# A change to a kernel

A Trainium2 kernel in Tile. Each change is traced through the code before it is run; then its result is given, and at the end why.

## The inputs

From the reference program:

~~~python
D_MODEL = 1024
BATCH = 1
SEQ = 512
DEPTH = 1
CHUNK = 64
SG_BLOCK = 128
A_WIDTH = 1024
A_GROUPS = 8
A_GROUP_DIM = A_WIDTH // A_GROUPS
B_WIDTH = 1024
B_GROUPS = 8
CONV_WIDTH = 3
D_FF = 4 * D_MODEL
N_BRANCHES = 2
EPS = 1e-6
IN_COLS = 2 * A_WIDTH + 3 * B_WIDTH + N_BRANCHES * D_MODEL
Q_BLOCK = 128
SB_HEAD_DIM = 64
SB_HEADS = (D_MODEL // 2) // SB_HEAD_DIM
SB_WIDTH = SB_HEADS * SB_HEAD_DIM
GLA_HEADS = 4
GLA_DV = (D_MODEL // 2) // GLA_HEADS
GLA_DK = GLA_DV // 2
GLA_VWIDTH = GLA_HEADS * GLA_DV
GLA_KWIDTH = GLA_HEADS * GLA_DK
GLA_GATE_RANK = 16
GLA_TAU = 16.0
MIX_WIDTH = SB_WIDTH + GLA_VWIDTH
D_FF_2 = 2816
N_MOD = 6
IN_SPLITS = (SB_WIDTH, SB_WIDTH, SB_WIDTH,
             GLA_KWIDTH, GLA_KWIDTH, GLA_VWIDTH,
             GLA_VWIDTH, GLA_GATE_RANK)
IN_WIDTH = sum(IN_SPLITS)
_drawn_inputs = setup_inputs
def setup_inputs(seed=0):
    out = dict(first_inputs(seed))
    for name, value in second_inputs(seed + 1).items():
        if name != "x":
            out[name + "_2"] = value
    return out
def setup_inputs(seed=0):
    import zlib
    import numpy as np
    out = dict(_drawn_inputs(seed))
    spreads = {}
    factors = {'b_gate': 8.0,
     'g_norm1_2': 2.686,
     'g_gla_out_2': 6.492,
     'g_norm2_2': 3.897,
     'b_conv_2': 8.0,
     'g_final_2': 2.878}
    for name, (base, spread) in spreads.items():
        noise = np.random.default_rng([zlib.crc32(name.encode()), seed]).standard_normal(out[name].shape)
        drawn = base * np.exp(spread * noise) if base else spread * noise
        out[name] = __import__('jax').numpy.asarray(drawn.astype(out[name].dtype))
    for name, factor in factors.items():
        out[name] = (out[name] * factor).astype(out[name].dtype)
    return out
~~~

## The kernel

This version passes the check below.

~~~python
from contextlib import ExitStack
import numpy as np
import concourse.bass as bass
import concourse.tile as tile
from concourse import masks, mybir
from concourse._compat import with_exitstack
F32 = mybir.dt.float32
F32R = mybir.dt.float32r
BF16 = mybir.dt.bfloat16
AF = mybir.ActivationFunctionType
ALU = mybir.AluOpType
T = 512
HT = 256
KT = 8
EPS = 1e-6
NEG = -1e30
SLOTS = 41
HALVES = (slice(0, HT), slice(HT, T))
VECS = [
    ("norm_mix_g", 8), ("b_gate", 16), ("norm_v_g", 8), ("conv_w", 24), ("norm_ff_g", 8),
    ("norm_final_g", 8), ("b_ada_2", 48), ("g_norm1_2", 8), ("b_fg2_2", 2),
    ("g_gla_out_2", 4), ("g_norm2_2", 8), ("w_conv_2", 132), ("b_conv_2", 44), ("g_final_2", 8),
]
VOFF = {}
_o = 0
for _n, _c in VECS:
    VOFF[_n] = _o
    _o += _c
NV = _o
class Slots:
    def __init__(self, pool, prefix, n):
        self.pool = pool
        self.avail = [f"{prefix}{i}" for i in range(n)]
        self.tag = {}
    def take(self, shape, dt, name):
        tag = self.avail.pop(0)
        t = self.pool.tile(list(shape), dt, tag=tag, name=name)
        self.tag[id(t)] = (tag, t)
        return t
    def give(self, *tiles):
        for t in tiles:
            self.avail.append(self.tag.pop(id(t))[0])
class Stream:
    def __init__(self, k, items, ahead_dma=4, ahead_split=4, reserve=5):
        self.k = k
        self.items = items
        self.ahead_dma = ahead_dma
        self.ahead_split = ahead_split
        self.reserve = reserve
        self.raw = {}
        self.half = []
        self.parts = {}
        self.n_dma = 0
        self.n_split = 0
        self.pos = 0
    def _dma(self):
        kind, ap, info = self.items[self.n_dma]
        t = self.k.slots.take([128, ap.shape[-1]], F32, "raw")
        self.k.nc.sync.dma_start(out=t, in_=ap)
        self.raw[self.n_dma] = t
        self.n_dma += 1
    def _high(self):
        while True:
            i = self.n_split
            kind, ap, info = self.items[i]
            while self.n_dma <= i:
                self._dma()
            raw = self.raw.pop(i)
            k = self.k
            self.n_split += 1
            if kind == "w":
                break
            k.ada_piece(raw, info)
            k.slots.give(raw)
        n = ap.shape[-1]
        hi = k.slots.take([128, n], F32R, "hi")
        lo = k.slots.take([128, n], F32R, "lo")
        k.nc.scalar.activation(out=hi, in_=raw, func=AF.Copy)
        self.half.append((i, raw, hi, lo))
    def _low(self):
        i, raw, hi, lo = self.half.pop(0)
        self.k.nc.vector.tensor_tensor(out=lo, in0=raw, in1=hi.bitcast(F32), op=ALU.subtract)
        self.parts[i] = (hi, lo)
        self.k.slots.give(raw)
    def load_ahead(self, n=None):
        while (
            self.n_dma < min(self.n_split + (n or self.ahead_dma), len(self.items))
            and len(self.k.slots.avail) > self.reserve
        ):
            self._dma()
    def work_ahead(self):
        while len(self.parts) < self.ahead_split:
            if self.n_split < len(self.items) and len(self.k.slots.avail) >= self.reserve + 2:
                self._high()
                self.load_ahead()
                if len(self.half) > 1:
                    self._low()
            else:
                break
    def next(self):
        i = self.pos
        while self.items[i][0] != "w":
            i += 1
        while i not in self.parts:
            if not self.half:
                self._high()
            self._low()
        self.pos = i + 1
        w = self.parts.pop(i)
        self.load_ahead()
        self.work_ahead()
        return w
    def done(self, w):
        self.k.slots.give(*w)
        self.load_ahead()
class Kern:
    def __init__(self, ctx, tc, d, out):
        self.tc = tc
        self.nc = tc.nc
        self.d = d
        self.out = out
        P = lambda name, bufs, **kw: ctx.enter_context(tc.tile_pool(name=name, bufs=bufs, **kw))
        self.const = P("const", 1)
        self.tp = P("tp", 8)
        self.sp = P("sp", 2)
        self.slots = Slots(P("slots", 1), "s", SLOTS)
        self.banks = Slots(P("ps", 1, space=bass.MemoryType.PSUM), "b", 8)
        self.now = 0
        self.seq = 0
        self.due = []
    def at(self, delay, fn, late=0):
        self.seq += 1
        self.due.append((self.now + delay, late, self.seq, fn))
    def tick(self):
        self.now += 1
        while True:
            ready = [e for e in self.due if e[0] <= self.now]
            if not ready:
                return
            e = min(ready, key=lambda e: e[:3])
            self.due.remove(e)
            e[3]()
    def drain(self):
        while self.due:
            self.tick()
    def tmp(self, n=T):
        t = self.tp.tile([128, T], F32, tag="tmp", name="tmp")
        return t if n == T else t[:, 0:n]
    def bank(self):
        return self.banks.take([128, T], F32, "mm")
    def pf(self, *ps):
        self.banks.give(*ps)
    def pair(self, dt=F32R, name="act"):
        return self.slots.take([128, 2, T], dt, name)
    def v(self, name, k):
        o = VOFF[name] + k
        return self.vec[:, o:o + 1]
    def split_act(self, src, dst, t=slice(0, T)):
        nc = self.nc
        nc.scalar.activation(out=dst[:, 0, t], in_=src, func=AF.Copy)
        nc.vector.tensor_tensor(
            out=dst[:, 1, t], in0=src, in1=dst[:, 0, t].bitcast(F32), op=ALU.subtract
        )
    def gemm(self, acts, ps, w, t=slice(0, T), ks=None, first=True, last=True):
        nc = self.nc
        hi, lo = w
        ks = list(range(len(acts))) if ks is None else ks
        full = t.stop - t.start == T
        for n, k in enumerate(ks):
            c = slice(k * 128, (k + 1) * 128)
            a = acts[k]
            st = first and n == 0
            en = last and n == len(ks) - 1
            nc.tensor.matmul(out=ps, lhsT=hi[:, c], rhs=a[:, 0, t], start=st, stop=False)
            nc.tensor.matmul(out=ps, lhsT=hi[:, c], rhs=a[:, 1, t], start=False, stop=False)
            nc.tensor.matmul(out=ps, lhsT=lo[:, c], rhs=a[:, 0, t], start=False, stop=en)
            if full and n == 3 and len(ks) > 4:
                self.tick()
    def proj(self, acts):
        w = self.stream.next()
        ps = self.bank()
        self.gemm(acts, ps, w)
        self.stream.done(w)
        return ps
    def proj_halves(self, acts, n, consume, whole=False):
        W, PS = [], []
        for hf in range(2):
            for i in range(n):
                if hf == 0:
                    W.append(self.stream.next())
                if whole:
                    if hf == 0:
                        PS.append(self.bank())
                    ps = PS[i]
                else:
                    ps = self.bank()
                self.gemm(acts, ps[:, HALVES[hf]], W[i], t=HALVES[hf])
                if hf == 1:
                    self.stream.done(W[i])
                if not whole:
                    consume(i, hf, ps)
                elif hf == 1:
                    consume(i, ps)
                self.tick()
    def proj_n(self, acts, ncol, consume):
        nc = self.nc
        for c in range(ncol):
            W = []
            for hf in range(2):
                banks = [self.bank() for _ in range(2)]
                for kp in range(4):
                    if hf == 0:
                        W.append(self.stream.next())
                    hi, lo = W[kp]
                    for kk in range(2):
                        k = kp * 2 + kk
                        a = acts[k]
                        cs = slice(kk * 512, (kk + 1) * 512)
                        for j in range(2):
                            t = slice(hf * HT + j * 128, hf * HT + (j + 1) * 128)
                            b = banks[j]
                            nc.tensor.matmul(out=b, lhsT=a[:, 0, t], rhs=hi[:, cs], start=(k == 0), stop=False)
                            nc.tensor.matmul(out=b, lhsT=a[:, 0, t], rhs=lo[:, cs], start=False, stop=False)
                            nc.tensor.matmul(out=b, lhsT=a[:, 1, t], rhs=hi[:, cs], start=False, stop=(k == KT - 1))
                    if hf == 1:
                        self.stream.done(W[kp])
                    if kp < 3:
                        self.tick()
                consume(c, hf, banks)
                self.pf(*banks)
                self.tick()
    def acc_new(self, n):
        both = self.slots.take([128, 2, T], F32, "acc")
        self.acc_tile = both
        self.accs = [both[:, i, :] for i in range(n)]
    def sq_acc(self, src, first, t=slice(0, T), gain=None, last=False):
        nc = self.nc
        for acc, g in zip(self.accs, [1.0, gain]):
            if first:
                nc.scalar.activation(out=acc[:, t], in_=src, func=AF.Square, scale=g)
            else:
                s = self.tmp(t.stop - t.start)
                nc.scalar.activation(out=s, in_=src, func=AF.Square, scale=g)
                eng = nc.vector if last else nc.gpsimd
                eng.tensor_tensor(out=acc[:, t], in0=acc[:, t], in1=s, op=ALU.add)
    def token_sums(self, accs, blocks):
        nc = self.nc
        ps = self.bank()
        o = 0
        for a in accs:
            for j in blocks:
                nc.tensor.matmul(
                    out=ps[:, o:o + 1], lhsT=a[:, j * 128:(j + 1) * 128], rhs=self.ones, start=True, stop=True
                )
                o += 1
        return ps
    def small(self, n, name):
        return self.sp.tile([128, n], F32, tag=name, name=name)
    def power(self, src, n, width):
        nc = self.nc
        ms = self.small(n, "ms")
        nc.vector.tensor_scalar(out=ms, in0=src, scalar1=1.0 / width, scalar2=EPS, op0=ALU.mult, op1=ALU.add)
        r = self.small(n, "rs")
        nc.gpsimd.tensor_tensor(out=r, in0=ms, in1=self.mhalf.to_broadcast([128, n]), op=ALU.pow)
        return r
    def bcast(self, cols):
        nc = self.nc
        ps = self.bank()
        for j, c in enumerate(cols):
            nc.tensor.matmul(
                out=ps[:, j * 128:(j + 1) * 128], lhsT=c.to_broadcast([128, 128]),
                rhs=self.ident, start=True, stop=True,
            )
        return ps
    def rstd_cols(self, hf):
        sums = self.token_sums(self.accs[:1], (2 * hf, 2 * hf + 1))
        r = self.power(sums[:, 0:2], 2, 1024)
        self.pf(sums)
        return [r[:, 0:1], r[:, 1:2]]
    def scaled(self, H, hf, cols, gain, bias):
        nc = self.nc
        rb = self.bcast(cols)
        t = HALVES[hf]
        low = []
        for k in range(KT):
            s = self.tmp(HT)
            nc.vector.scalar_tensor_tensor(
                out=s, in0=self.X[:, k, t], scalar=gain(k), in1=rb[:, 0:HT], op0=ALU.mult, op1=ALU.mult
            )
            if len(H) <= k:
                H.append(self.pair())
            h = H[k]
            b = bias(k)
            nc.scalar.activation(out=h[:, 0, t], in_=s, func=AF.Identity, bias=b)
            low.append((h, s, b))
            if k >= 2:
                self.low_part(t, *low.pop(0))
        for e in low:
            self.low_part(t, *e)
        self.pf(rb)
    def low_part(self, t, h, s, b):
        self.nc.vector.scalar_tensor_tensor(
            out=h[:, 1, t], in0=s, scalar=b, in1=h[:, 0, t].bitcast(F32), op0=ALU.add, op1=ALU.subtract
        )
    def ada_piece(self, raw, n):
        nc = self.nc
        junk = self.tp.tile([128, 1024], F32, tag="junk", name="junk", bufs=1)
        nc.vector.tensor_tensor_reduce(
            out=junk, in0=raw, in1=self.csilu, op0=ALU.mult, op1=ALU.add, scale=1.0, scalar=0.0,
            accum_out=self.mod[:, n:n + 1],
        )
        if n % 8 == 7:
            self.at(1, lambda: self.ada_end(n // 8))
    def ada_end(self, j):
        nc = self.nc
        vec = lambda name, j=0: self.vec[:, VOFF[name] + j * 8:VOFF[name] + j * 8 + 8]
        dst = self.mod[:, j * 8:(j + 1) * 8]
        nc.vector.tensor_tensor(out=dst, in0=dst, in1=vec("b_ada_2", j), op=ALU.add)
        if j in (2, 5):
            nc.vector.tensor_scalar_add(dst, dst, 1.0)
        if j in (1, 4):
            nc.vector.scalar_tensor_tensor(
                out=dst, in0=dst, scalar=1.0, in1=vec("g_norm1_2" if j == 1 else "g_norm2_2"),
                op0=ALU.add, op1=ALU.mult,
            )
        if j == 1:
            nc.vector.tensor_tensor(out=dst, in0=dst, in1=vec("norm_final_g"), op=ALU.mult)
        if j == 5:
            self.slots.give(self.csilu)
    def m(self, j, k):
        return self.mod[:, j * 8 + k:j * 8 + k + 1]
    def setup(self):
        nc, d, c = self.nc, self.d, self.const
        self.vec = c.tile([128, NV], F32, name="vec")
        self.X = c.tile([128, KT, T], F32, name="x")
        nc.scalar.dma_start(out=self.vec, in_=d["vec"])
        for hf in range(2):
            for g in range(2):
                nc.sync.dma_start(out=self.X[:, 4 * g:4 * g + 4, HALVES[hf]], in_=d["x"][hf, g])
            if hf == 0:
                self.stream.load_ahead(2)
        self.stream.load_ahead()
        self.ones = c.tile([128, 1], F32, name="ones")
        nc.gpsimd.memset(self.ones, 1.0)
        self.mhalf = c.tile([128, 1], F32, name="mhalf")
        nc.gpsimd.memset(self.mhalf, -0.5)
        self.ident = c.tile([128, 128], F32, name="ident")
        masks.make_identity(nc, self.ident)
        self.identb = c.tile([128, 128], BF16, name="identb")
        nc.gpsimd.tensor_copy(out=self.identb, in_=self.ident)
        mk = self.tmp(128)
        nc.gpsimd.memset(mk, 0.0)
        nc.gpsimd.affine_select(
            out=mk, in_=mk, pattern=[[-1, 128]], compare_op=ALU.is_gt, fill=NEG, base=0, channel_multiplier=1
        )
        self.maskb = c.tile([128, 128], BF16, name="maskb")
        nc.gpsimd.tensor_copy(out=self.maskb, in_=mk)
        self.fg2 = c.tile([16, 256], F32, name="fg2")
        self.mod = c.tile([128, 48], F32, name="mod")
    def late_setup(self):
        nc, d = self.nc, self.d
        self.csilu = self.slots.take([128, 1024], F32, "csilu")
        nc.gpsimd.dma_start(out=self.csilu, in_=d["c"].rearrange("o n -> (o n)").partition_broadcast(128))
        self.wst = self.slots.take([128, 8, 128], F32, "wst")
        nc.gpsimd.dma_start(out=self.wst, in_=d["wst"])
        self.bsb = self.slots.take([128, 8, 128], F32, "bsb")
        nc.gpsimd.dma_start(
            out=self.bsb,
            in_=d["bs"].rearrange("g i -> (g i)").partition_broadcast(128).rearrange("p (g i) -> p g i", i=128),
        )
        nc.gpsimd.dma_start(out=self.fg2, in_=d["fg2"])
        nc.gpsimd.memset(self.wst[64:128, :, 0:64], 0.0)
    def block1(self):
        nc = self.nc
        X = self.X
        XG = [self.pair() for _ in range(KT)]
        g = lambda k: self.v("norm_mix_g", k)
        def gained(hf):
            t = HALVES[hf]
            for k in range(KT):
                x = X[:, k, t]
                nc.scalar.activation(out=XG[k][:, 0, t], in_=x, func=AF.Copy, scale=g(k))
                nc.vector.scalar_tensor_tensor(
                    out=XG[k][:, 1, t], in0=x, scalar=g(k), in1=XG[k][:, 0, t].bitcast(F32),
                    op0=ALU.mult, op1=ALU.subtract,
                )
        R = []
        def sums(hf):
            t = HALVES[hf]
            for k in range(KT):
                self.sq_acc(X[:, k, t], k == 0, t, last=True)
            self.at(2, lambda: R.extend(self.rstd_cols(hf)))
        H = []
        def whole():
            rb = self.bcast(R)
            for k in range(KT):
                self.at(k + 1, lambda k=k: h_tile(k, rb))
        def h_tile(k, rb):
            s = self.tmp()
            nc.vector.scalar_tensor_tensor(
                out=s, in0=X[:, k, :], scalar=g(k), in1=rb, op0=ALU.mult, op1=ALU.mult
            )
            h = self.pair()
            self.split_act(s, h)
            H.append(h)
            if k == KT - 1:
                self.pf(rb)
                self.slots.give(self.acc_tile)
        self.acc_new(1)
        gained(0)
        self.at(1, lambda: gained(1))
        self.at(1, lambda: sums(0))
        self.at(4, lambda: sums(1))
        self.at(8, self.late_setup)
        self.at(8, whole)
        V = {}
        vts = [self.slots.take([128, 2, T], F32, "vg") for _ in range(4)]
        ss = self.small(8, "ss")
        def v_out(c, hf, banks):
            for j in range(2):
                n = hf * 2 + j
                t = vts[n][:, c, :]
                nc.scalar.activation(out=t, in_=banks[j], func=AF.Gelu, scale=R[n])
                junk = self.tmp()
                nc.scalar.activation(out=junk, in_=t, func=AF.Square, accum_out=ss[:, c * 4 + n:c * 4 + n + 1])
                V[n, c] = t
        self.proj_n(XG, 2, v_out)
        self.slots.give(*XG)
        nc.scalar.activation(out=self.csilu, in_=self.csilu, func=AF.Silu)
        U = {}
        def emit_u(g):
            ps = self.proj(H)
            t = self.tmp()
            nc.scalar.activation(out=t, in_=ps, func=AF.Gelu)
            self.pf(ps)
            U[g] = t
        def vnorm():
            s4 = self.small(4, "s4")
            nc.vector.tensor_tensor(out=s4, in0=ss[:, 0:4], in1=ss[:, 4:8], op=ALU.add)
            rs = self.power(s4, 4, 1024)
            for c in range(2):
                for j in range(4):
                    nc.vector.tensor_scalar_mul(V[j, c], V[j, c], rs[:, j:j + 1])
        A = []
        def emit_gate(g):
            ps = self.bank()
            c, o = divmod(g, 4)
            for n in range(4):
                nc.tensor.matmul(
                    out=ps[:, n * 128:(n + 1) * 128], lhsT=V[n, c][:, o * 128:(o + 1) * 128],
                    rhs=self.wst[:, g, :], start=True, stop=True,
                )
            t = self.tmp()
            nc.vector.scalar_tensor_tensor(
                out=t.rearrange("p (n i) -> p n i", i=128), in0=ps.rearrange("p (n i) -> p n i", i=128),
                scalar=self.v("norm_v_g", g),
                in1=self.bsb[:, g, :].unsqueeze(1).to_broadcast([128, 4, 128]), op0=ALU.mult, op1=ALU.add,
            )
            self.pf(ps)
            nc.vector.tensor_tensor(out=t, in0=t, in1=U.pop(g), op=ALU.mult)
            a = self.pair()
            self.split_act(t, a)
            A.append(a)
        vnorm()
        emit_u(0)
        self.tick()
        emit_u(1)
        self.tick()
        for g in range(8):
            emit_gate(g)
            if g + 2 < 8:
                emit_u(g + 2)
                self.tick()
        self.slots.give(self.wst, self.bsb, *vts)
        def gated(inp, bias):
            ps = self.proj(H)
            s = self.tmp()
            nc.scalar.activation(out=s, in_=ps, func=AF.Sigmoid, bias=bias)
            self.pf(ps)
            self.tick()
            return s, self.proj(inp)
        D, dts = [], []
        for i in range(8):
            s, ps = gated(A, self.v("b_gate", i))
            if i % 2 == 0:
                dts.append(self.pair(F32, "da"))
            t = dts[-1][:, i % 2, :]
            nc.vector.tensor_tensor(out=t, in0=s, in1=ps, op=ALU.mult)
            self.pf(ps)
            D.append(t)
            self.tick()
        self.slots.give(*A)
        Cc = []
        for i in range(8):
            ps = self.proj(H)
            cg = self.tmp()
            nc.scalar.activation(out=cg, in_=ps, func=AF.Copy)
            self.pf(ps)
            self.tick()
            ps = self.proj(H)
            z = self.tmp()
            nc.vector.tensor_tensor(out=z, in0=cg, in1=ps, op=ALU.mult)
            self.pf(ps)
            y = self.tmp()
            nc.vector.tensor_scalar_mul(y, z, self.v("conv_w", 16 + i))
            for j in (1, 0):
                n = 2 - j
                nc.vector.scalar_tensor_tensor(
                    out=y[:, n:T], in0=z[:, 0:T - n], scalar=self.v("conv_w", j * 8 + i), in1=y[:, n:T],
                    op0=ALU.mult, op1=ALU.add,
                )
            self.tick()
            ps = self.proj(H)
            nc.vector.tensor_tensor(out=y, in0=y, in1=ps, op=ALU.mult)
            self.pf(ps)
            c = self.pair()
            self.split_act(y, c)
            Cc.append(c)
            self.tick()
        M = []
        for i in range(8):
            s, ps = gated(Cc, self.v("b_gate", 8 + i))
            nc.vector.tensor_tensor(out=s, in0=s, in1=ps, op=ALU.mult)
            self.pf(ps)
            nc.vector.tensor_tensor(out=s, in0=s, in1=D[i], op=ALU.add)
            if i % 2:
                self.slots.give(dts[i // 2])
            m = self.pair()
            self.split_act(s, m)
            M.append(m)
            self.tick()
        self.slots.give(*H, *Cc)
        XG = []
        self.acc_new(1)
        for i in range(8):
            ps = self.proj(M)
            x = X[:, i, :]
            nc.vector.tensor_tensor(out=x, in0=x, in1=ps, op=ALU.add)
            self.pf(ps)
            g = self.v("norm_ff_g", i)
            a = self.pair()
            nc.scalar.activation(out=a[:, 0, :], in_=x, func=AF.Copy, scale=g)
            nc.vector.scalar_tensor_tensor(
                out=a[:, 1, :], in0=x, scalar=g, in1=a[:, 0, :].bitcast(F32), op0=ALU.mult, op1=ALU.subtract
            )
            XG.append(a)
            self.sq_acc(x, i == 0)
            self.tick()
        self.slots.give(*M)
        r2 = self.slots.take([128, T], F32, "r2")
        def ff_scale():
            sums = self.token_sums(self.accs, range(4))
            ms = self.small(4, "ms")
            nc.vector.tensor_scalar(
                out=ms, in0=sums[:, 0:4], scalar1=1.0 / 1024, scalar2=EPS, op0=ALU.mult, op1=ALU.add
            )
            self.pf(sums)
            nc.vector.reciprocal(out=ms, in_=ms)
            self.slots.give(self.acc_tile)
            def put():
                rb = self.bcast([ms[:, j:j + 1] for j in range(4)])
                nc.vector.tensor_copy(out=r2, in_=rb)
                self.pf(rb)
            self.at(2, put)
        self.at(2, ff_scale)
        for grp in range(4):
            Z = []
            for f in range(8):
                ps = self.proj(XG)
                t = self.tmp()
                nc.scalar.activation(out=t, in_=ps, func=AF.Relu)
                nc.vector.tensor_tensor(out=t, in0=t, in1=ps, op=ALU.mult)
                self.pf(ps)
                z = self.pair()
                self.split_act(t, z)
                Z.append(z)
                self.tick()
            def add(i, ps, t=slice(0, T)):
                s = self.tmp(t.stop - t.start)
                nc.vector.tensor_tensor(out=s, in0=ps[:, t], in1=r2[:, t], op=ALU.mult)
                self.pf(ps)
                x = X[:, i, t]
                nc.vector.tensor_tensor(out=x, in0=x, in1=s, op=ALU.add)
            if grp < 3:
                for i in range(8):
                    add(i, self.proj(Z))
                    self.tick()
                self.slots.give(*Z)
        self.slots.give(*XG)
        self.acc_new(2)
        for i in range(3):
            add(i, self.proj(Z))
            self.sq_acc(X[:, i, :], i == 0, gain=self.v("norm_final_g", i))
            self.tick()
        H2 = []
        def add_half(n, hf, ps):
            i = 3 + n
            t = HALVES[hf]
            add(i, ps, t)
            self.sq_acc(X[:, i, t], False, t, self.v("norm_final_g", i))
            if n == 4:
                self.at(2 - hf, lambda: self.between_blocks(H2, hf))
        self.proj_halves(Z, 5, add_half)
        self.slots.give(*Z, r2)
        return H2
    def between_blocks(self, H, hf):
        nc = self.nc
        sums = self.token_sums(self.accs, (2 * hf, 2 * hf + 1))
        ms = self.small(4, "ms8")
        nc.vector.tensor_scalar(
            out=ms[:, 0:2], in0=sums[:, 0:2], scalar1=1.0 / 1024, scalar2=EPS, op0=ALU.mult, op1=ALU.add
        )
        nc.vector.tensor_scalar_mul(ms[:, 2:4], sums[:, 2:4], 1.0 / 1024)
        self.pf(sums)
        r = self.small(6, "r6")
        mh = self.mhalf.to_broadcast([128, 2])
        nc.gpsimd.tensor_tensor(out=r[:, 0:2], in0=ms[:, 0:2], in1=mh, op=ALU.pow)
        nc.vector.reciprocal(out=ms[:, 0:2], in_=ms[:, 0:2])
        nc.vector.tensor_tensor(out=ms[:, 2:4], in0=ms[:, 2:4], in1=ms[:, 0:2], op=ALU.mult)
        nc.vector.tensor_scalar_add(ms[:, 2:4], ms[:, 2:4], EPS)
        nc.gpsimd.tensor_tensor(out=r[:, 2:4], in0=ms[:, 2:4], in1=mh, op=ALU.pow)
        nc.vector.tensor_tensor(out=r[:, 4:6], in0=r[:, 0:2], in1=r[:, 2:4], op=ALU.mult)
        def put():
            self.scaled(H, hf, [r[:, 4:5], r[:, 5:6]], lambda k: self.m(1, k), lambda k: self.m(0, k))
            self.at(12, own)
        def own():
            rb = self.bcast([r[:, 0:1], r[:, 1:2]])
            for k in range(KT):
                x = self.X[:, k, HALVES[hf]]
                nc.vector.scalar_tensor_tensor(
                    out=x, in0=x, scalar=self.v("norm_final_g", k), in1=rb[:, 0:HT], op0=ALU.mult, op1=ALU.mult
                )
            self.pf(rb)
        self.at(1, put)
        if hf == 1:
            self.slots.give(self.acc_tile)
    def att_start(self):
        self.att = [(p, qb) for p in range(4) for qb in range(4)]
        self.at(1, self.att_next)
    def att_next(self):
        if not self.att:
            return
        if self.att[0][0] not in self.QK:
            self.at(1, self.att_next)
            return
        p, qb = self.att.pop(0)
        nc = self.nc
        qk = self.QK[p]
        nk = (qb + 1) * 128
        Z = [self.bank() for _ in range(2)]
        for h in range(2):
            s = slice(h * 64, h * 64 + 64)
            nc.tensor.matmul(
                out=Z[h][:, 0:nk], lhsT=qk[s, 0, qb * 128:nk], rhs=qk[s, 1, 0:nk], start=True, stop=False
            )
            nc.tensor.matmul(
                out=Z[h][:, nk - 128:nk], lhsT=self.identb, rhs=self.maskb, start=False, stop=True
            )
        if qb == 3:
            self.slots.give(qk)
        at = self.pair(F32, "att")
        a = [at[:, h, 0:nk] for h in range(2)]
        z = [Z[h][:, 0:nk] for h in range(2)]
        for h in range(2):
            nc.scalar.activation(out=a[h], in_=z[h], func=AF.Abs)
        for h in range(2):
            nc.scalar.activation(out=a[h], in_=a[h], func=AF.Exp, scale=-1.0)
        for h in range(2):
            nc.scalar.activation(out=a[h], in_=a[h], func=AF.Ln, bias=1.0)
        def logs():
            ct = self.pair(F32, "cum")
            c = ct[:, :, 0:nk]
            for h in range(2):
                nc.vector.scalar_tensor_tensor(out=a[h], in0=z[h], scalar=0.0, in1=a[h], op0=ALU.max, op1=ALU.add)
            for h in range(2):
                nc.vector.tensor_tensor_scan(
                    out=c[:, h, ::-1], data0=self.ones.to_broadcast([128, nk]), data1=a[h][:, ::-1],
                    initial=0.0, op0=ALU.mult, op1=ALU.add,
                )
            for h in range(2):
                nc.vector.tensor_tensor(out=c[:, h, :], in0=z[h], in1=c[:, h, :], op=ALU.subtract)
                self.pf(Z[h])
            self.slots.give(at)
            self.at(1, lambda: weights(ct, c))
        def weights(ct, c):
            nc.scalar.activation(out=c, in_=c, func=AF.Exp)
            self.at(0, self.att_next)
            self.at(1, lambda: turn(ct, c), 1)
        def turn(ct, c):
            W = []
            for h in range(2):
                tr = self.bank()
                for b in range(qb + 1):
                    nc.tensor.transpose(tr[:, b * 128:(b + 1) * 128], c[:, h, b * 128:(b + 1) * 128], self.ident)
                w = self.tmp()
                if h == 0:
                    nc.vector.tensor_copy(out=w[:, 0:nk], in_=tr[:, 0:nk])
                else:
                    nc.scalar.activation(out=w[:, 0:nk], in_=tr[:, 0:nk], func=AF.Copy)
                self.pf(tr)
                W.append(w)
            self.slots.give(ct)
            self.at(1, lambda: pv(W))
        def pv(W):
            if qb == 0:
                self.pv = self.bank()
            for h in range(2):
                for b in range(qb + 1):
                    nc.tensor.matmul(
                        out=self.pv[h * 64:h * 64 + 64, qb * 128:(qb + 1) * 128],
                        lhsT=self.SV[b][:, p * 128 + h * 64:p * 128 + h * 64 + 64],
                        rhs=W[h][:, b * 128:(b + 1) * 128], start=(b == 0), stop=(b == qb),
                    )
            if qb == 3:
                m = self.pair()
                self.split_act(self.pv, m)
                self.pf(self.pv)
                self.MIX[p] = m
        self.at(1, logs)
    def block2(self, H):
        nc = self.nc
        X = self.X
        self.QK, self.MIX = {}, {}
        svt = [self.pair(F32, "sv") for _ in range(2)]
        self.SV = [svt[j // 2][:, j % 2, :] for j in range(4)]
        def put(dst):
            def f(c, hf, banks):
                for j in range(2):
                    (nc.scalar.copy if j else nc.vector.tensor_copy)(out=dst[hf * 2 + j], in_=banks[j])
            return f
        self.proj_n(H, 1, put(self.SV))
        nc.scalar.preload_act_table_set("natural_log_exp_and_others")
        def emit_qk(p):
            t = self.pair(F32, "qk")
            for i in range(2):
                ps = self.proj(H)
                if i == 0:
                    nc.vector.tensor_scalar_mul(t[:, 0, :], ps, 0.125)
                else:
                    nc.scalar.copy(out=t[:, 1, :], in_=ps)
                    self.QK[p] = t
                self.pf(ps)
                self.tick()
        emit_qk(0)
        self.att_start()
        ps = self.proj(H)
        gf = self.tmp()
        nc.vector.tensor_copy(out=gf[0:16, :], in_=ps[0:16, :])
        self.pf(ps)
        reset = self.slots.take([128, T], F32, "reset")
        nc.gpsimd.memset(reset, 1.0)
        nc.gpsimd.memset(reset.rearrange("p (c t) -> p c t", t=64)[:, :, 0:1], 0.0)
        cum = self.pair(F32, "gcum")
        dec = self.sp.tile([128, 2, 8], F32, tag="dec", name="dec")
        def gate1(i):
            ps = self.bank()
            nc.tensor.matmul(out=ps, lhsT=self.fg2[:, i * 128:(i + 1) * 128], rhs=gf[0:16, :], start=True, stop=True)
            b = self.v("b_fg2_2", i)
            y = self.tmp()
            a = cum[:, i, :]
            nc.vector.tensor_scalar(out=y, in0=ps, scalar1=b, scalar2=0.0, op0=ALU.add, op1=ALU.min)
            nc.scalar.activation(out=a, in_=ps, func=AF.Abs, bias=b)
            self.pf(ps)
            nc.scalar.activation(out=a, in_=a, func=AF.Exp, scale=-1.0)
            nc.scalar.activation(out=a, in_=a, func=AF.Ln, bias=1.0)
            self.at(1, lambda: gate2(i, y))
        def gate2(i, y):
            cu = cum[:, i, :]
            nc.vector.tensor_tensor(out=y, in0=y, in1=cu, op=ALU.subtract)
            nc.vector.tensor_tensor_scan(
                out=cu, data0=reset, data1=y, initial=0.0, op0=ALU.mult, op1=ALU.add
            )
            c3 = cu.rearrange("p (c t) -> p c t", t=64)
            nc.scalar.activation(out=dec[:, i, :].unsqueeze(2), in_=c3[:, :, 63:64], func=AF.Exp, scale=1.0 / 16)
            y3 = y.rearrange("p (c t) -> p c t", t=64)
            nc.vector.tensor_tensor(
                out=y3, in0=c3[:, :, 63:64].to_broadcast([128, 8, 64]), in1=c3, op=ALU.subtract
            )
            nc.scalar.activation(out=cu, in_=y, func=AF.Exp, scale=1.0 / 16)
            if i == 1:
                self.slots.give(reset)
        self.at(2, lambda: gate1(0))
        self.at(3, lambda: gate1(1))
        self.tick()
        emit_qk(1)
        kn = self.pair(F32, "kn")
        def turn_k(i):
            tr = self.bank()
            for b in range(4):
                nc.tensor.transpose(tr[:, b * 128:(b + 1) * 128], cum[:, i, b * 128:(b + 1) * 128], self.ident)
            nc.scalar.copy(out=kn[:, i, :], in_=tr)
            self.pf(tr)
            if i == 1:
                self.slots.give(cum)
        for i in range(2):
            ps = self.proj(H)
            kd = cum[:, i, :]
            nc.vector.tensor_tensor(out=kd, in0=kd, in1=ps, op=ALU.mult)
            self.pf(ps)
            self.at(2, lambda i=i: turn_k(i))
            self.tick()
        emit_qk(2)
        emit_qk(3)
        gvt = [self.pair(F32, "gv") for _ in range(2)]
        GV = [gvt[j // 2][:, j % 2, :] for j in range(4)]
        self.proj_n(H, 1, put(GV))
        S = [self.slots.take([128, 8, 128], F32, "state") for _ in range(2)]
        def states(i, par, banks):
            b_ = self.bank()
            banks.append(b_)
            s = slice(par * 64, par * 64 + 64)
            for b in range(4):
                for h in range(2):
                    nc.tensor.matmul(
                        out=b_[h * 64:h * 64 + 64, b * 128:(b + 1) * 128],
                        lhsT=kn[s, i, b * 128 + h * 64:b * 128 + h * 64 + 64],
                        rhs=GV[b][s, (i * 2 + h) * 128:(i * 2 + h + 1) * 128], start=True, stop=True,
                    )
            if par == 0:
                self.at(1, lambda: states(i, 1, banks))
                return
            for c in range(8):
                src = banks[c % 2][:, (c // 2) * 128:(c // 2 + 1) * 128]
                if c == 0:
                    nc.vector.tensor_copy(out=S[i][:, c, :], in_=src)
                else:
                    nc.vector.scalar_tensor_tensor(
                        out=S[i][:, c, :], in0=S[i][:, c - 1, :], scalar=dec[:, i, c:c + 1], in1=src,
                        op0=ALU.mult, op1=ALU.add,
                    )
            self.pf(*banks)
            if i == 1:
                self.slots.give(kn, *gvt)
        gq = self.pair(F32, "gq")
        self.at(1, lambda: states(0, 0, []))
        self.at(3, lambda: states(1, 0, []))
        O = []
        SQ = []
        def outs(hd):
            i, h = divmod(hd, 2)
            if h == 0:
                O.append(self.pair(F32, "o"))
                SQ.append(self.pair(F32, "sq"))
            s = slice(h * 64, h * 64 + 64)
            ps = self.bank()
            for c in range(8):
                nc.tensor.matmul(
                    out=ps[:, c * 64:(c + 1) * 64], lhsT=S[i][s, c, :], rhs=gq[s, i, c * 64:(c + 1) * 64],
                    start=True, stop=True,
                )
            nc.vector.tensor_copy(out=O[i][:, h, :], in_=ps)
            nc.scalar.activation(out=SQ[i][:, h, :], in_=ps, func=AF.Square)
            self.pf(ps)
            if hd == 3:
                self.slots.give(gq, *S)
                self.at(2, norm1)
        R = []
        def norm1():
            sums = self.token_sums([SQ[i][:, h, :] for i in range(2) for h in range(2)], range(4))
            R.append(self.power(sums[:, 0:16], 16, 128))
            self.pf(sums)
            self.slots.give(*SQ)
            for i in range(4):
                self.at(2 + i // 2, lambda i=i: norm2(i))
        def norm2(i):
            rb = self.bcast([R[0][:, 4 * i + j:4 * i + j + 1] for j in range(4)])
            o = O[i // 2][:, i % 2, :]
            nc.vector.scalar_tensor_tensor(
                out=o, in0=o, scalar=self.v("g_gla_out_2", i), in1=rb, op0=ALU.mult, op1=ALU.mult
            )
            self.pf(rb)
            self.normed += 1
        self.normed = 0
        for i in range(2):
            ps = self.proj(H)
            nc.vector.tensor_scalar_mul(gq[:, i, :], ps, 0.125)
            self.pf(ps)
            if i == 1:
                for hd in range(4):
                    self.at(2 + hd, lambda hd=hd: outs(hd))
            self.tick()
        GG = []
        for i in range(4):
            ps = self.proj(H)
            if i % 2 == 0:
                g2 = self.pair(F32, "gg")
                GG.append(g2)
            nc.vector.tensor_copy(out=g2[:, i % 2, :], in_=ps)
            self.pf(ps)
            self.tick()
        self.slots.give(*H)
        W, PS = [], []
        order = [k for k in (0, 1, 2, 3)]
        for i in range(3):
            W.append(self.stream.next())
            PS.append(self.bank())
            if i == 0:
                while self.att or 3 not in self.MIX or self.normed < 4:
                    self.tick()
                mix = [self.MIX[p] for p in range(4)]
            self.gemm(mix, PS[i], W[i], ks=order, last=False)
            if i == 0:
                for h in range(2):
                    nc.scalar.activation(out=GG[h], in_=GG[h], func=AF.Silu)
                    nc.vector.tensor_tensor(out=GG[h], in0=GG[h], in1=O[h], op=ALU.mult)
                    for j in range(2):
                        mm = self.pair()
                        self.split_act(GG[h][:, j, :], mm)
                        mix.append(mm)
                self.slots.give(*GG, *O)
            self.tick()
        self.slots.give(*svt)
        self.acc_new(1)
        def add(i, ps, t=slice(0, T)):
            x = X[:, i, t]
            nc.vector.scalar_tensor_tensor(
                out=x, in0=ps[:, t], scalar=self.m(2, i), in1=x, op0=ALU.mult, op1=ALU.add
            )
            self.pf(ps)
            self.sq_acc(x, i == 0, t)
        for i in range(3):
            self.gemm(mix, PS[i], W[i], ks=[4, 5, 6, 7], first=False)
            self.stream.done(W[i])
            add(i, PS[i])
            self.tick()
        H2 = []
        def add_half(n, hf, ps):
            add(3 + n, ps, HALVES[hf])
            if n == 4:
                self.at(2 - hf, lambda: self.norm2(H2, hf))
        self.proj_halves(mix, 5, add_half)
        self.slots.give(*mix)
        return H2
    def norm2(self, H, hf):
        cols = self.rstd_cols(hf)
        if hf == 1:
            self.slots.give(self.acc_tile)
        self.at(1, lambda: self.scaled(H, hf, cols, lambda k: self.m(4, k), lambda k: self.m(3, k)))
    def conv(self, ps, i):
        nc = self.nc
        y = self.tmp()
        nc.scalar.activation(
            out=y, in_=ps, func=AF.Identity, scale=self.v("w_conv_2", 88 + i), bias=self.v("b_conv_2", i)
        )
        for j in (1, 0):
            n = 2 - j
            nc.vector.scalar_tensor_tensor(
                out=y[:, n:T], in0=ps[:, 0:T - n], scalar=self.v("w_conv_2", j * 44 + i), in1=y[:, n:T],
                op0=ALU.mult, op1=ALU.add,
            )
        self.pf(ps)
        return y
    def ffn2(self, H):
        nc = self.nc
        X = self.X
        gates = {}
        Z = []
        def up(f, part, ps):
            y = self.conv(ps, f + 22 * (1 - part))
            if part == 0:
                nc.scalar.activation(out=y, in_=y, func=AF.Silu)
                gates[f] = y
                return
            nc.vector.tensor_tensor(out=y, in0=y, in1=gates.pop(f), op=ALU.mult)
            z = self.pair()
            self.split_act(y, z)
            Z.append(z)
        def add(i, ps, t=slice(0, T)):
            x = X[:, i, t]
            nc.vector.scalar_tensor_tensor(
                out=x, in0=ps[:, t], scalar=self.m(5, i), in1=x, op0=ALU.mult, op1=ALU.add
            )
            self.pf(ps)
        self.proj_halves(H, 4, lambda i, ps: up(i // 2, i % 2, ps), whole=True)
        for grp in range(3):
            for f in range(grp * 8, min(grp * 8 + 8, 22)):
                if f < 2:
                    continue
                for part in range(2):
                    up(f, part, self.proj(H))
                    self.tick()
            if grp < 2:
                for i in range(8):
                    add(i, self.proj(Z))
                    self.tick()
                self.slots.give(*Z)
                Z = []
        self.slots.give(*H)
        self.acc_new(1)
        for i in range(3):
            add(i, self.proj(Z))
            self.sq_acc(X[:, i, :], i == 0)
            self.tick()
        def add_half(n, hf, ps):
            i = 3 + n
            t = HALVES[hf]
            add(i, ps, t)
            self.sq_acc(X[:, i, t], False, t)
            if n == 4:
                self.at(2 - 2 * hf, lambda: self.finish(hf))
        self.proj_halves(Z, 5, add_half)
        self.drain()
    def finish(self, hf):
        nc = self.nc
        cols = self.rstd_cols(hf)
        def put():
            rb = self.bcast(cols)
            for g in range(4):
                s = self.tmp()
                for j in range(2):
                    k = 2 * g + j
                    nc.vector.scalar_tensor_tensor(
                        out=s[:, j * HT:(j + 1) * HT], in0=self.X[:, k, HALVES[hf]], scalar=self.v("g_final_2", k),
                        in1=rb[:, 0:HT], op0=ALU.mult, op1=ALU.mult,
                    )
                nc.sync.dma_start(out=self.out[hf, g], in_=s)
            self.pf(rb)
        self.at(1, put)
@with_exitstack
def body(ctx: ExitStack, tc: tile.TileContext, d, out):
    k = Kern(ctx, tc, d, out)
    win, win2 = d["w_in"], d["w_in_2"]
    items = []
    add = lambda ap: items.append(("w", ap, None))
    for i in range(8):
        add(d["w_v"][i])
    for i in range(8):
        add(win[i])
    for i in range(8):
        add(win[32 + i])
        add(d["w_proj_a"][i])
    for i in range(8):
        add(win[16 + i])
        add(win[24 + i])
        add(win[8 + i])
    for i in range(8):
        add(win[40 + i])
        add(d["w_proj_b"][i])
    for i in range(8):
        add(d["w_out"][i])
    for g in range(4):
        for i in range(8):
            add(d["w_ff1"][g * 8 + i])
        for i in range(8):
            add(d["w_ff2"][g * 8 + i])
    first = items
    items = []
    n = 0
    for i, it in enumerate(first):
        items.append(it)
        if i >= 10 and i % 2 == 0 and n < 48:
            items.append(("a", d["w_ada"][n], n))
            n += 1
    for i in range(4):
        add(d["w_sv"][i])
    for i in (0, 4, 16, 1, 5, 10, 11, 2, 6, 3, 7):
        add(win2[i])
    for i in range(4):
        add(d["w_gv"][i])
    for i in (8, 9, 12, 13, 14, 15):
        add(win2[i])
    for i in range(8):
        add(d["w_out_2"][i])
    for g in range(3):
        for f in range(g * 8, min(g * 8 + 8, 22)):
            add(d["w_up"][22 + f])
            add(d["w_up"][f])
        for i in range(8):
            add(d["w_down"][g * 8 + i] if g < 2 else d["w_down3"][i])
    with tc.manual_schedule():
        k.stream = Stream(k, items)
        k.setup()
        H = k.block1()
        H = k.block2(H)
        k.ffn2(H)
def _a(w):
    kk, c = w.shape
    return np.ascontiguousarray(w.reshape(kk // 128, 128, c // 128, 128).transpose(2, 1, 0, 3)).reshape(c // 128, 128, kk)
def _b(w):
    c = w.shape[1]
    return np.ascontiguousarray(w.reshape(4, 2, 128, c // 512, 512).transpose(3, 0, 2, 1, 4)).reshape(c // 512 * 4, 128, 1024)
def _cols(v):
    return np.asarray(v).reshape(-1, 128)
def _arrays(inputs):
    x = {n: np.asarray(a) for n, a in inputs.items()}
    w_in, w_in2 = x["w_in"][0], x["w_in_2"][0]
    up, down = x["w_up_2"][0], x["w_down_2"][0]
    gf = np.concatenate([w_in2[:, 3072:3088], np.zeros((1024, 112), w_in2.dtype)], axis=1)
    arrays = {
        "x": x["x"][0].T.reshape(2, 4, 128, 2, 256).transpose(3, 0, 2, 1, 4),
        "vec": np.concatenate([_cols(x[n]) for n, _ in VECS], axis=0).T,
        "bs": x["b_s"][0],
        "wst": x["w_s"][0].transpose(2, 0, 1),
        "fg2": x["w_fg2_2"][0],
        "w_v": _b(w_in[:, 1024:2048]),
        "w_in": _a(np.concatenate([w_in[:, :1024], w_in[:, 2048:]], axis=1)),
        "w_proj_a": _a(x["w_proj_a"][0]),
        "w_proj_b": _a(x["w_proj_b"][0]),
        "w_out": _a(x["w_out"][0]),
        "w_ff1": _a(x["w_ff1"][0]),
        "w_ff2": np.concatenate([_a(x["w_ff2"][0][g * 1024:(g + 1) * 1024]) for g in range(4)], axis=0),
        "w_ada": x["w_ada_2"][0].T.reshape(48, 128, 1024),
        "c": x["c_2"],
        "w_sv": _b(w_in2[:, 1024:1536]),
        "w_gv": _b(w_in2[:, 2048:2560]),
        "w_in_2": _a(np.concatenate(
            [w_in2[:, :1024], w_in2[:, 1536:2048], w_in2[:, 2560:3072], gf], axis=1)),
        "w_out_2": _a(x["w_out_2"][0]),
        "w_up": _a(up),
        "w_down": np.concatenate([_a(down[g * 1024:(g + 1) * 1024]) for g in range(2)], axis=0),
        "w_down3": _a(down[2048:]),
    }
    return {n: np.ascontiguousarray(a) for n, a in arrays.items()}
OUT_SHAPE = (2, 4, 128, 512)
def kernel(**inputs):
    import concourse.bacc as _bacc
    from concourse.bass_utils import run_bass_kernel_spmd as _run
    arrays = _arrays(inputs)
    nc = _bacc.Bacc("TRN2", target_bir_lowering=False, num_devices=1)
    d = {
        n: nc.dram_tensor(f"in_{n}_dram", a.shape, mybir.dt.from_np(a.dtype), kind="ExternalInput").ap()
        for n, a in arrays.items()
    }
    out = nc.dram_tensor("out_0_dram", OUT_SHAPE, F32, kind="ExternalOutput").ap()
    with tile.TileContext(nc) as tc:
        body(tc, d, out)
    r = _run(nc, [{f"in_{n}_dram": a for n, a in arrays.items()}], core_ids=[0])
    got = r.results[0]["out_0_dram"].reshape(2, 4, 128, 2, 256)
    return np.ascontiguousarray(got.transpose(0, 4, 1, 3, 2)).reshape(1, 512, 1024)
~~~

## The check

Each version is built for the chip and then run in the instruction-level simulator with its race detector on. The run must end, and the outputs must be finite and agree with the reference within bounds. A version can fail by a data race, a semaphore race, a deadlock, NaN or inf, wrong values, a read of memory that it has not written, or a refusal by the build. The simulator fills memory that was never written with NaN and refuses most reads of bytes that still belong to an earlier tile. Tile gives a tile its slot at its first write; tiles of one tag take their slots in the order in which the code first writes them, while other ready work may be reordered; a deadlock over slots is found when the kernel is built. The race detector takes semaphore waits and drains, with what follows from them, as order. Queue order serves between TensorE's matmuls and transposes, except in the row-tile case below; on another engine it does not order a compute instruction's write after an earlier compute instruction's read, whatever the distance. It also counts as data races, when nothing orders them, two engines on one PSUM bank and 32-partition quadrant, reads included; two matmuls from different row tiles of one tiling mode into one bank and quadrant; and two Pool instructions in which different Q7 cores both read or both write the same 16 partitions, the cores being counted from each operand's start partition. A wait on an engine's compute instruction covers its earlier compute instructions. Most reads of SBUF or PSUM bytes last written under another tensor's name are refused, padding included.

## Change 1, to the kernel above

~~~diff
--- before.py
+++ after.py
@@ -227,7 +227,6 @@
                     if kp < 3:
                         self.tick()
                 consume(c, hf, banks)
-                self.pf(*banks)
                 self.tick()
     def acc_new(self, n):
         both = self.slots.take([128, 2, T], F32, "acc")
@@ -389,12 +388,12 @@
             t = HALVES[hf]
             for k in range(KT):
                 self.sq_acc(X[:, k, t], k == 0, t, last=True)
-            self.at(2, lambda: R.extend(self.rstd_cols(hf)))
+            self.at(3, lambda: R.extend(self.rstd_cols(hf)))
         H = []
         def whole():
             rb = self.bcast(R)
             for k in range(KT):
-                self.at(k + 1, lambda k=k: h_tile(k, rb))
+                self.at(k // 2 * 2, lambda k=k: h_tile(k, rb))
         def h_tile(k, rb):
             s = self.tmp()
             nc.vector.scalar_tensor_tensor(
@@ -408,15 +407,22 @@
                 self.slots.give(self.acc_tile)
         self.acc_new(1)
         gained(0)
+        self.stream.ahead_split = 1
         self.at(1, lambda: gained(1))
-        self.at(1, lambda: sums(0))
-        self.at(4, lambda: sums(1))
+        self.at(3, lambda: sums(0))
+        self.at(3, lambda: setattr(self.stream, "ahead_split", 4))
+        self.at(5, lambda: sums(1))
+        self.at(9, whole)
         self.at(8, self.late_setup)
-        self.at(8, whole)
         V = {}
         vts = [self.slots.take([128, 2, T], F32, "vg") for _ in range(4)]
         ss = self.small(8, "ss")
         def v_out(c, hf, banks):
+            if c == 0:
+                self.at(4, lambda: v_gelu(c, hf, banks))
+            else:
+                v_gelu(c, hf, banks)
+        def v_gelu(c, hf, banks):
             for j in range(2):
                 n = hf * 2 + j
                 t = vts[n][:, c, :]
@@ -424,6 +430,7 @@
                 junk = self.tmp()
                 nc.scalar.activation(out=junk, in_=t, func=AF.Square, accum_out=ss[:, c * 4 + n:c * 4 + n + 1])
                 V[n, c] = t
+            self.pf(*banks)
         self.proj_n(XG, 2, v_out)
         self.slots.give(*XG)
         nc.scalar.activation(out=self.csilu, in_=self.csilu, func=AF.Silu)
@@ -597,9 +604,9 @@
             i = 3 + n
             t = HALVES[hf]
             add(i, ps, t)
-            self.sq_acc(X[:, i, t], False, t, self.v("norm_final_g", i))
+            self.sq_acc(X[:, i, t], False, t, self.v("norm_final_g", i), last=n > 2)
             if n == 4:
-                self.at(2 - hf, lambda: self.between_blocks(H2, hf))
+                self.at(2, lambda: self.between_blocks(H2, hf))
         self.proj_halves(Z, 5, add_half)
         self.slots.give(*Z, r2)
         return H2
@@ -700,7 +707,7 @@
                 self.pf(tr)
                 W.append(w)
             self.slots.give(ct)
-            self.at(1, lambda: pv(W))
+            self.at(2, lambda: pv(W))
         def pv(W):
             if qb == 0:
                 self.pv = self.bank()
@@ -727,6 +734,7 @@
             def f(c, hf, banks):
                 for j in range(2):
                     (nc.scalar.copy if j else nc.vector.tensor_copy)(out=dst[hf * 2 + j], in_=banks[j])
+                self.pf(*banks)
             return f
         self.proj_n(H, 1, put(self.SV))
         nc.scalar.preload_act_table_set("natural_log_exp_and_others")
@@ -911,13 +919,13 @@
             self.tick()
         self.slots.give(*svt)
         self.acc_new(1)
-        def add(i, ps, t=slice(0, T)):
+        def add(i, ps, t=slice(0, T), last=False):
             x = X[:, i, t]
             nc.vector.scalar_tensor_tensor(
                 out=x, in0=ps[:, t], scalar=self.m(2, i), in1=x, op0=ALU.mult, op1=ALU.add
             )
             self.pf(ps)
-            self.sq_acc(x, i == 0, t)
+            self.sq_acc(x, i == 0, t, last=last)
         for i in range(3):
             self.gemm(mix, PS[i], W[i], ks=[4, 5, 6, 7], first=False)
             self.stream.done(W[i])
@@ -925,9 +933,9 @@
             self.tick()
         H2 = []
         def add_half(n, hf, ps):
-            add(3 + n, ps, HALVES[hf])
+            add(3 + n, ps, HALVES[hf], n > 2)
             if n == 4:
-                self.at(2 - hf, lambda: self.norm2(H2, hf))
+                self.at(2, lambda: self.norm2(H2, hf))
         self.proj_halves(mix, 5, add_half)
         self.slots.give(*mix)
         return H2
@@ -995,7 +1003,7 @@
             i = 3 + n
             t = HALVES[hf]
             add(i, ps, t)
-            self.sq_acc(X[:, i, t], False, t)
+            self.sq_acc(X[:, i, t], False, t, last=n > 2)
             if n == 4:
                 self.at(2 - 2 * hf, lambda: self.finish(hf))
         self.proj_halves(Z, 5, add_half)
~~~

### Trace

1. Hunks, in order.
 - `proj_n`: `self.pf(*banks)` removed (two PSUM banks per half).
 - `sums`: `rstd_cols` delay 2 to 3; `whole`: `h_tile` delays `k // 2 * 2`.
 - Schedule: `ahead_split` set to 1, back to 4 at tick 3; `sums(0)` 1 to 3, `sums(1)` 4 to 5, `whole` 8 to 9.
 - `v_out` defers column block 0 by 4 ticks to `v_gelu`, which ends with `self.pf(*banks)`.
 - `add_half` in block1: last two squares added on VectorE; `between_blocks` delay 2 for both halves.
 - `pv` delay 1 to 2.
 - `put` in block2 gains `self.pf(*banks)`.
 - block2 `add` gains `last`; `self.norm2` delay 2 for both halves.
 - ffn2 `sq_acc` gains `last=n > 2`.

2. Is every bank of `proj_n` still given back exactly once? Callers are `proj_n(XG, 2, v_out)`, `proj_n(H, 1, put(self.SV))` and `proj_n(H, 1, put(GV))`. `put` frees after both copies. `v_gelu` frees after the last read of `banks[j]`, on both branches of `v_out`. Closed: one give per take, each after the last access in program order, so a bufs=1 tag never waits on a later instruction.

3. Tick table for the first `proj_n`. Each (c, hf) makes three ticks, then consume, then one tick.
 - Consumes fall at now = 3, 7, 11, 15.
 - `sums(0)` runs at 3 and `rstd_cols(0)` at 6; `sums(1)` at 5 and `rstd_cols(1)` at 8.
 - `v_gelu(0,0)` is due at 3+4 = 7 and `v_gelu(0,1)` at 11; (1,0) is direct at 11, (1,1) at 15.
 
 Does `R[n]` exist at each? At 7, R has 2 entries and indices 0, 1 are read. At 11, R has 4 and indices 2, 3 are read, then 0, 1. At 15, 2 and 3. `whole` at 9 calls `bcast(R)` with four columns. R is appended in order 0,1 then 2,3. The lambdas capture `c, hf, banks` as parameters of one `v_out` call, so nothing binds late.

4. Is H complete before `emit_u(0)`? `h_tile` fires at 9, 9, 11, 11, 13, 13, 15, 15. A delay of 0 inside `tick` is picked up because the `while True` loop recomputes `ready`. Sequence numbers keep k in order, so `H.append` stays ordered, and k = 7 at tick 15 frees `rb` and `acc_tile`. Tick 16 ends `proj_n`. Eight tiles exist.

5. PSUM count over that span. Ticks 4 to 7: two deferred banks plus two current, plus one for `rstd_cols` at 6, is 5. At 7 two return. At 8: two deferred plus the sums bank, then two new. At 9: four plus `rb` is 5. At 12 to 15: `rb` plus two. The peak is 5 of 8.

6. Slot count, since `take` pops from a list of 41.
 - `setup` loads 4 raws: 37 left; `acc`, XG and `vts` leave 24.
 - kp0: first weight forced, item 0 raw returned, one load: 22; with `ahead_split` 1 the loop takes items 1 and 2, ending at 17, parts {1}, half [2].
 - kp1 ends at 15, kp2 at 13.
 - At tick 3 `ahead_split` is 4; kp3 fills parts {4,5,6,7}, half [8], twelve loads in all, 6 left.
 - hf 1: four `done` calls and one load: 13. `late_setup` at 8 takes 3: 10.
 - c = 1, hf 0: `next` for item 4 ends at 8; h tiles at 9 leave 6; `work_ahead` needs 7 and stops; h tiles at 11 leave 4.
 - hf 1: 6, then 4 after tick 13, then 6, 8, 6 after tick 15, 7 with `acc_tile`, 9 with the last `done`.
 
 The minimum is 4, no pop from empty. `n_split` is 10 there, so the first ada item (index 11) is not processed before the `Silu` on `csilu`.

7. Small tiles. Tags `ms` and `rs` have two slots: `rstd_cols(0)` and `(1)` use them. The third `power` is in `vnorm`, after `proj_n`, and the last read of R is at tick 15. All eight `ss` columns are written by (0,0), (0,1), (1,0), (1,1) before `s4` reads them. No early overwrite.

8. Does the later `between_blocks(H2, 1)` write H in time? Let its consume fall at N. `proj_halves` ticks once (N+1), so the call now fires inside block2. In `proj_n(H, 1, ...)`, hf 0 ticks are N+2 (`between_blocks`), N+3 (`put`, `scaled`), N+4, then N+5 after consume. Matmuls on half 1 are emitted only after N+5. Half 0: with T0 = N-5, `scaled` ran at T0+3 and created the eight pairs. The read of half 1 follows its writes in program order. `own` at N+15 scales X long before block2's `add`. `acc_tile` is given at N+2, before block2's `acc_new`.

9. The same question for `self.norm2(H2, 1)`: fires at N+2, `scaled` at N+3. In `ffn2`, `proj_halves(H, 4, ..., whole=True)` ticks N+2 to N+5 during hf 0, which reads half 0 only; hf 1 starts after N+5. Banks: up to four PS plus one transient, under 8. The write leads by two ticks.

10. `pv` two ticks after `turn`. The chain from `att_next` at t: `logs` t+1, `weights` t+2 (with the next `att_next`), `turn` t+3, `pv` t+5. The next block's `turn` also lands at t+5; can it take its two `tmp` buffers while the older W pair lives? `turn` carries late = 1 and `tick` sorts by (due, late, seq), so `pv` goes first. Live `tmp`: two W, `gf`, at most two gate `y`, so 5 of 8. `self.pv` is freed by qb 3 before the next p's qb 0 takes a bank, as the pv calls stay in order. The loop `while self.att or 3 not in self.MIX or self.normed < 4` waits for the last `pv`, and `svt` is given after it. The mix pair is taken one tick later, one slot, with a reserve of 5 left by the stream.

11. `last=n > 2` switches an add from GpSimd to VectorE with both operands in SBUF, fp32, starting at partition 0: legal and the same sum. The order between the earlier GpSimd add on `acc[:, t]` and this one is a tile dependency, for which Tile emits the semaphore. The Trainium skill's SBUF page says the two engines may contend for the shared port, which costs time only. The call `add(3 + n, ps, HALVES[hf], n > 2)` matches the new signature.

12. Weighing. No fault was met. The riskiest access is the deferred `scale=R[n]` in `v_gelu`, closed by `R.extend` at ticks 6 and 8 before the reads at 7 and 11; second is H's half 1 in block2, closed by `scaled` at N+3 ahead of N+5. The forecast is that the check passes.

Verdict before the run: it passes the check (chance of passing: 93 in 100).

### Result

The version passed the check.

## Why change 1 passed

A near version read memory that it had not written, or went out of bounds:

~~~text
RuntimeError: Attempt to read data for psum tensor mm_363 (id: 6) accessed memory that's partially uninitialized
~~~

From that version to this one:

~~~diff
--- before.py
+++ after.py
@@ -394,5 +394,5 @@
             rb = self.bcast(R)
             for k in range(KT):
-                self.at(k + 1, lambda k=k: h_tile(k, rb))
+                self.at(k // 2 * 2, lambda k=k: h_tile(k, rb))
         def h_tile(k, rb):
             s = self.tmp()
@@ -413,5 +413,5 @@
         self.at(3, lambda: setattr(self.stream, "ahead_split", 4))
         self.at(5, lambda: sums(1))
-        self.at(8, whole)
+        self.at(9, whole)
         self.at(8, self.late_setup)
         V = {}
~~~

The weakest place is `rb = self.bcast(R)` in `whole`. `bcast` writes 128 columns of a 512-column bank per entry of `R`, while `h_tile` reads all of `rb`, so `R` must already hold four entries.

`sums(1)` now runs at tick 5, and its `self.at(3, lambda: R.extend(self.rstd_cols(hf)))` falls due at 8. The code's rule in `tick` is the key `e[:3]`: due tick, then late flag, then sequence number.

The near version had `self.at(8, whole)`. `whole` was registered before `proj_n` began, so it carries a lower sequence number than the `R.extend` entry registered at tick 5. Both fell due at 8 and `whole` ran first, with two entries. Columns 0 to 255 of `rb` were written and 256 to 511 were not. That fits "psum tensor mm_363" being "partially uninitialized"; the reader is likely `h_tile`'s `in1=rb`, as the message does not name it.

Here `self.at(9, whole)` puts the broadcast one tick after `R` is complete. The kernel before the change was protected by `sums(1)` at 4 with delay 2, so `R` was full at 6.

Moving `whole` alone would put the last tile at 9 + 8 = 17, after `proj_n`'s sixteenth tick, leaving seven tiles for `emit_u(0)` (not run). `k // 2 * 2` ends at 15.

On a chip. No chip run of this version is shown, and a pass in the simulator leaves that open.

The trace in hindsight. Step 3 decided it: `rstd_cols(1)` at 8 and `whole` at 9 give `bcast(R)` four columns. Step 4 closes the companion risk, eight `H` tiles by tick 15. Step 12 ranks `scale=R[n]` as the riskiest access, whereas the near version's run points to `bcast(R)`, which step 3 had already closed. The pass agrees with the counts in steps 5 and 6 (bank peak 5, slot minimum 4) and with the emission order in steps 8 to 10.

To carry over. When delays in a tick-driven schedule move, list each producer and consumer of a Python list such as `R` with due tick, late flag and registration order: on an equal tick and late flag the earlier-registered callback runs first and may see the list half filled.
